# A change to a kernel

A Trainium2 kernel in Tile. Each change is traced through the code before it is run; then its result is given, and at the end why.

## The inputs

From the reference program:

~~~python
D_MODEL = 2048
BATCH = 1
SEQ = 512
DEPTH = 1
CHUNK = 64
Q_BLOCK = 128
HEAD_DIM = 64
D_MIX = D_MODEL
N_GROUPS = 4
GROUP_W = D_MIX // N_GROUPS
SB_HEADS = GROUP_W // HEAD_DIM
SB_WINDOW = 1024
DIFF_HEADS = GROUP_W // (2 * HEAD_DIM)
DIFF_WINDOW = 1024
LRU_BLOCKS = 8
LRU_BW = GROUP_W // LRU_BLOCKS
LRU_C = 8.0
LRU_CONV = 4
SC_CONV = 3
D_FF = 2 * D_MODEL
FFN_CONV = 3
N_BUCKETS = 32
MAX_DISTANCE = 128
N_IN_BLOCKS = 11
IN_COLS = N_IN_BLOCKS * GROUP_W
NORM_EPS = 1e-6
NEG_INF = -1e30
kernel_name = "hybrid_parallel_group_stream_encoder"
_drawn_inputs = setup_inputs
def setup_inputs(seed: int = 0) -> dict:
    key = jax.random.key(seed)
    ks = jax.random.split(key, 17)
    f32 = jnp.float32
    nrm = lambda k, s: jax.random.normal(k, s, dtype=f32)
    u = jax.random.uniform(ks[11], (DEPTH, GROUP_W), dtype=f32, minval=0.9, maxval=0.999)
    a0 = u ** (1.0 / LRU_C)
    return {
        "x": nrm(ks[0], (BATCH, SEQ, D_MODEL)),
        "norm_gains": 1.0 + 0.01 * nrm(ks[1], (DEPTH, 4, D_MODEL)),
        "w_in": nrm(ks[2], (DEPTH, D_MODEL, IN_COLS)) * D_MODEL ** -0.5,
        "w_out": nrm(ks[3], (DEPTH, D_MIX, D_MODEL)) * D_MIX ** -0.5,
        "rel_bias": 0.5 * nrm(ks[4], (N_BUCKETS, DIFF_HEADS)),
        "diff_lambda": 0.1 * nrm(ks[5], (DEPTH, 4, HEAD_DIM)),
        "diff_subln_g": 1.0 + 0.01 * nrm(ks[6], (DEPTH, 2 * HEAD_DIM)),
        "lru_conv_w": nrm(ks[7], (DEPTH, LRU_CONV, GROUP_W)) * LRU_CONV ** -0.5,
        "lru_conv_b": 0.01 * nrm(ks[8], (DEPTH, GROUP_W)),
        "lru_w_gate": nrm(ks[9], (DEPTH, 2, LRU_BLOCKS, LRU_BW, LRU_BW)) * LRU_BW ** -0.5,
        "lru_b_gate": 0.01 * nrm(ks[10], (DEPTH, 2, GROUP_W)),
        "lru_lambda": jnp.log(a0) - jnp.log1p(-a0),
        "sc_conv_w": nrm(ks[12], (DEPTH, SC_CONV, GROUP_W)) * SC_CONV ** -0.5,
        "ffn_w_up": nrm(ks[13], (DEPTH, D_MODEL, 2 * D_FF)) * D_MODEL ** -0.5,
        "ffn_conv_w": nrm(ks[14], (DEPTH, FFN_CONV, 2 * D_FF)) * FFN_CONV ** -0.5,
        "ffn_w_down": nrm(ks[15], (DEPTH, D_FF, D_MODEL)) * D_FF ** -0.5,
    }
def setup_inputs(seed=0):
    import zlib
    import numpy as np
    out = dict(_drawn_inputs(seed))
    spreads = {}
    factors = {'norm_gains': 3.023,
     'diff_subln_g': 64.0,
     'lru_conv_b': 15.893,
     'lru_b_gate': 64.0,
     'diff_lambda': 2.903}
    for name, (base, spread) in spreads.items():
        noise = np.random.default_rng([zlib.crc32(name.encode()), seed]).standard_normal(out[name].shape)
        drawn = base * np.exp(spread * noise) if base else spread * noise
        out[name] = __import__('jax').numpy.asarray(drawn.astype(out[name].dtype))
    for name, factor in factors.items():
        out[name] = (out[name] * factor).astype(out[name].dtype)
    return out
~~~

## The kernel

This version passes the check below.

~~~python
from contextlib import ExitStack
import numpy as np
import concourse.bass as bass
import concourse.tile as tile
from concourse import mybir
from concourse._compat import with_exitstack
F32 = mybir.dt.float32
F32R = mybir.dt.float32r
AF = mybir.ActivationFunctionType
ALU = mybir.AluOpType
PSUM = bass.MemoryType.PSUM
DRAM = bass.MemoryType.DRAM
P = 128
S = 512
D = 2048
KT = D // P
FF = 2 * D
EPS = 1e-6
AHEAD = 1000000
ALL = slice(0, S)
HALVES = (slice(0, S // 2), slice(S // 2, S))
NEG = -1e30
LAM_INIT = 0.8 - 0.6
PC = {}
_n = 0
for _name, _w in (("g", 64), ("lru_w", 16), ("lru_b", 4), ("b_gate", 8), ("lam", 4), ("sc_w", 12),
                  ("ffn_w", 192), ("sub_g", 1), ("dl", 256), ("rel", 4)):
    PC[_name] = _n
    _n += _w
NPAR = _n
CI, CT, C1, CJ, CH = 0, 128, 256, 384, 512
NCON = CH + 640
KB = {0: (0, 512), 1: (512, 384), 3: (896, 128), 2: (1024, 256)}
BANKS = ((0, 512, (0,)), (512, 512, (1, 3)), (1024, 256, (2,)))
@with_exitstack
def trunk(ctx: ExitStack, tc: tile.TileContext, xT, params, consts, wgate, w_in, w_out, w_up, w_dn, out):
    nc = tc.nc
    V, A, G, T = nc.vector, nc.scalar, nc.gpsimd, nc.tensor
    ctx.enter_context(tc.manual_schedule(engines={mybir.EngineType.PE}))
    const = ctx.enter_context(tc.tile_pool(name="const", bufs=1))
    act = ctx.enter_context(tc.tile_pool(name="act", bufs=1))
    wp = ctx.enter_context(tc.tile_pool(name="wp", bufs=3))
    big = ctx.enter_context(tc.tile_pool(name="big", bufs=16))
    dram = ctx.enter_context(tc.tile_pool(name="dram", bufs=1, space=DRAM))
    mm = ctx.enter_context(tc.tile_pool(name="mm", bufs=4, space=PSUM))
    pa = ctx.enter_context(tc.tile_pool(name="pa", bufs=4, space=PSUM))
    def mm_tile():
        return mm.tile([P, S], F32, name="mm")
    def pa_tile():
        return pa.tile([P, S], F32, name="pa")
    par = const.tile([P, NPAR], F32, name="par")
    with tc.high_priority(offset=AHEAD):
        nc.sync.dma_start(out=par[:, 0:64], in_=params[:, 0:64])
    con = const.tile([P, CH], F32, name="con")
    eps = const.tile([P, 1], F32, name="eps")
    V.memset(eps, EPS)
    ident = con[:, CI:CI + P]
    ones = con[:, C1:C1 + P]
    flip = con[:, CJ:CJ + P]
    def pc(name, i=0):
        return par[:, PC[name] + i:PC[name] + i + 1]
    def gain(i, k):
        return pc("g", i * KT + k)
    A.preload_act_table_set("natural_log_exp_and_others")
    def chunk(src, pieces=1):
        with tc.high_priority(offset=AHEAD):
            raw = wp.tile([P, 2, S], F32, name="w_raw")
            hi = wp.tile([P, 2, S], F32R, name="w_hi")
            lo = wp.tile([P, 2, S], F32R, name="w_lo")
            for i in range(pieces):
                sl = slice(2 * i // pieces, 2 * (i + 1) // pieces)
                nc.sync.dma_start(out=raw[:, sl], in_=src[:, sl])
                A.copy(out=hi[:, sl], in_=raw[:, sl])
                V.tensor_tensor(out=lo[:, sl], in0=raw[:, sl], in1=hi[:, sl].bitcast(F32), op=ALU.subtract)
        return hi, lo
    beside = {}
    clock = [0]
    def at(block, fn):
        assert block >= clock[0], (block, clock[0])
        beside.setdefault(block, []).append(fn)
    def tick():
        clock[0] += 1
        for fn in beside.pop(clock[0], ()):
            fn()
    def flush():
        while beside:
            tick()
    def matmul3(ps, sh, sl, mh, ml, first, last):
        T.matmul(ps, lhsT=sh, rhs=mh, start=first, stop=False)
        T.matmul(ps, lhsT=sh, rhs=ml, start=False, stop=False)
        T.matmul(ps, lhsT=sl, rhs=mh, start=False, stop=last)
    def group(chunks, hi, lo, order, evac, pool_tile=mm_tile, ts=ALL, before=None, tokens_out=False):
        n = len(chunks)
        w = ts.stop - ts.start
        pss = [pool_tile()[:, 0:w] for _ in range(4)]
        for c in range(n):
            if before is not None:
                before(c)
            fine = before is not None and c == 0
            wh, wl = chunk(chunks[c], 2 if fine else 1)
            for u, kk in ([(u, kk) for kk in range(2) for u in range(4)] if fine else
                          [(u, kk) for u in range(4) for kk in range(2)]):
                us = slice(u * P, (u + 1) * P)
                k = order[2 * c + kk]
                first, last = c == 0 and kk == 0, c == n - 1 and kk == 1
                if tokens_out:
                    matmul3(pss[u], hi[k][:, us], lo[k][:, us], wh[:, kk], wl[:, kk], first, last)
                else:
                    matmul3(pss[u], wh[:, kk, us], wl[:, kk, us], hi[k][:, ts], lo[k][:, ts], first, last)
                if last:
                    with tc.high_priority(offset=AHEAD):
                        more = evac(u, pss[u])
                    if more is not None:
                        more()
                if kk == 1:
                    tick()
    def split(src, hi, lo, scale=None):
        if scale is None:
            A.copy(out=hi, in_=src)
            V.tensor_tensor(out=lo, in0=src, in1=hi.bitcast(F32), op=ALU.subtract)
        else:
            A.activation(out=hi, in_=src, func=AF.Copy, scale=scale)
            V.scalar_tensor_tensor(out=lo, in0=src, scalar=scale, in1=hi.bitcast(F32),
                                   op0=ALU.mult, op1=ALU.subtract)
    def rstd_of(ss, n, dst, tmp):
        w = dst.shape[-1]
        v = tmp()[:, 0:w]
        V.tensor_scalar(out=v, in0=ss, scalar1=1.0 / n, scalar2=EPS, op0=ALU.mult, op1=ALU.add)
        y = tmp()[:, 0:w]
        A.activation(out=y, in_=ss, func=AF.Ln, scale=1.0 / n, bias=eps)
        A.activation(out=y, in_=y, func=AF.Exp, scale=-0.5)
        V.tensor_tensor(out=v, in0=v, in1=y, op=ALU.mult)
        V.tensor_tensor(out=v, in0=v, in1=y, op=ALU.mult)
        V.tensor_scalar(out=v, in0=v, scalar1=-0.5, scalar2=1.5, op0=ALU.mult, op1=ALU.add)
        V.tensor_tensor(out=dst, in0=v, in1=y, op=ALU.mult)
    held_back = []
    def traced():
        return len(nc.cur_bb.bb.instructions)
    def after_act(mark):
        held_back[:] = [i for i in list(nc.cur_bb.bb.instructions)[mark:] if type(i).__name__ == "InstActivation"]
    def order_act(ins):
        for i in held_back:
            if i.name != ins.ins.name:
                tc.add_manual_dep(ins.ins, i.name, mybir.DependencyInfo(
                    mybir.DependencyClass.NoSync, mybir.DependencyReason.DATA), reason="table sets")
        return ins
    act_h = [act.tile([P, S], F32R, name=f"ah{k}") for k in range(KT)]
    act_l = [act.tile([P, S], F32R, name=f"al{k}") for k in range(KT)]
    natural = list(range(KT))
    y_d = [dram.tile([P, S], F32, name=f"y_d{k}") for k in range(KT)]
    x1_d = [dram.tile([P, 4, S], F32, name=f"x1_d{q}") for q in range(4)]
    f_d = dram.tile([4, 640], F32, name="f_d")
    with ExitStack() as ph:
        t2p = ph.enter_context(tc.tile_pool(name="t2p", bufs=8))
        t5p = ph.enter_context(tc.tile_pool(name="t5p", bufs=6))
        ph1 = ph.enter_context(tc.tile_pool(name="ph1", bufs=1))
        sm = ph.enter_context(tc.tile_pool(name="sm", bufs=4))
        def t2(dt=F32):
            return t2p.tile([P, S], dt, name="t2")
        def t515():
            return t2p.tile([P, 515], F32, name="t515", bufs=2)
        def t5(dt=F32):
            return t5p.tile([P, 1280], dt, name="t5")
        def big_tile(dt=F32):
            return big.tile([P, S], dt, name="big")
        ssum = ph1.tile([P, S], F32, name="ssum")
        def load_x(c):
            with tc.high_priority(offset=AHEAD):
                xr = t5()[:, 0:2 * S].rearrange("p (k t) -> p k t", k=2)
                if c > 0:
                    nc.sync.dma_start(out=xr, in_=xT[2 * c:2 * c + 2].rearrange("k p t -> p k t"))
                for kk in range(2):
                    k = 2 * c + kk
                    if c == 0:
                        nc.sync.dma_start(out=xr[:, kk], in_=xT[k])
                    split(xr[:, kk], act_h[k], act_l[k], gain(0, k))
                for kk in range(2):
                    sq = t2()
                    A.activation(out=sq, in_=xr[:, kk], func=AF.Square)
                    if c + kk == 0:
                        G.tensor_copy(out=ssum, in_=sq)
                    else:
                        G.tensor_tensor(out=ssum, in0=ssum, in1=sq, op=ALU.add)
        wg = ph1.tile([P, 8, P], F32, name="wg")
        tri_r = const.tile([P, P], F32R, name="tri_r")
        ones_r = const.tile([P, P], F32R, name="ones_r")
        rstd0 = ph1.tile([P, S], F32, name="rstd0")
        rstd0q = ph1.tile([P, S], F32, name="rstd0q")
        rcol = ph1.tile([P, 4], F32, name="rcol")
        def load_consts():
            nc.sync.dma_start(out=par[:, 64:NPAR], in_=params[:, 64:NPAR])
            nc.sync.dma_start(out=con, in_=consts[:, 0:CH])
            nc.sync.dma_start(out=wg, in_=wgate)
            A.copy(out=tri_r, in_=con[:, CT:CT + P])
            A.copy(out=ones_r, in_=ones)
        def norm0():
            ps = pa_tile()
            T.matmul(ps, lhsT=ones, rhs=ssum, start=True, stop=True)
            with tc.high_priority(offset=AHEAD):
                rstd_of(ps, D, rstd0, t2)
            V.tensor_scalar(out=rstd0q, in0=rstd0, scalar1=0.125, scalar2=0.0, op0=ALU.mult, op1=ALU.add)
        def norm0_columns():
            ps = pa_tile()
            for tb in range(4):
                T.matmul(ps[:, tb:tb + 1], lhsT=rstd0[:, tb * P:(tb + 1) * P], rhs=ident[:, 0:1],
                         start=True, stop=True)
            V.tensor_copy(out=rcol, in_=ps[:, 0:4])
        def first(c):
            for n in ((0, 1) if c == 0 else (c + 1,) if c < 7 else ()):
                load_x(n)
            if c == 2:
                load_consts()
        at(25, norm0)
        at(50, norm0_columns)
        def in_group(g, evac, order=natural, **kw):
            group([w_in[g, c] for c in range(8)], act_h, act_l, order, evac, **kw)
        def mul_rstd(dst, ps, r=None):
            V.tensor_tensor(out=dst, in0=ps, in1=rstd0 if r is None else r, op=ALU.mult)
        def store_y(k, y):
            nc.sync.dma_start(out=y_d[k], in_=y)
        def lru_group(pair, before=None):
            xs, gs = {}, {}
            def evac(u, ps):
                b = 2 * pair + u // 2
                if u % 2 == 0:
                    xs[b] = t515()
                    V.memset(xs[b][:, 0:3], 0.0)
                    mul_rstd(xs[b][:, 3:515], ps)
                else:
                    gs[b] = big_tile()
                    mul_rstd(gs[b], ps)
            in_group(pair, evac, before=before)
            return xs, gs
        lru0 = lru_group(0, first)
        negb = ph1.tile([P, 8], F32, name="negb")
        V.tensor_scalar(out=negb, in0=par[:, PC["b_gate"]:PC["b_gate"] + 8], scalar1=-1.0, scalar2=0.0,
                        op0=ALU.mult, op1=ALU.add)
        lam_ap = par[:, PC["lam"]:PC["lam"] + 4]
        sp8 = ph1.tile([P, 4], F32, name="sp8")
        nsp8 = ph1.tile([P, 4], F32, name="nsp8")
        la_e = ph1.tile([P, 4], F32, name="la_e")
        la_s = ph1.tile([P, 4], F32, name="la_s")
        la_q = ph1.tile([P, 4], F32, name="la_q")
        la_m = ph1.tile([P, 4], F32, name="la_m")
        V.scalar_tensor_tensor(out=la_e, in0=lam_ap, scalar=-1.0, in1=lam_ap, op0=ALU.mult, op1=ALU.max)
        A.activation(out=la_e, in_=la_e, func=AF.Exp, scale=-1.0)
        V.tensor_scalar(out=la_s, in0=la_e, scalar1=2.0, scalar2=0.0, op0=ALU.add, op1=ALU.add)
        V.reciprocal(out=la_s, in_=la_s)
        V.tensor_tensor(out=la_s, in0=la_s, in1=la_e, op=ALU.mult)
        V.tensor_tensor(out=la_q, in0=la_s, in1=la_s, op=ALU.mult)
        V.memset(la_m, 1.0 / 17)
        for n in (15, 13, 11, 9, 7, 5, 3, 1):
            V.tensor_tensor(out=la_m, in0=la_m, in1=la_q, op=ALU.mult)
            V.tensor_scalar(out=la_m, in0=la_m, scalar1=1.0 / n, scalar2=0.0, op0=ALU.add, op1=ALU.add)
        V.tensor_tensor(out=la_m, in0=la_m, in1=la_s, op=ALU.mult)
        V.tensor_scalar(out=la_e, in0=lam_ap, scalar1=-1.0, scalar2=0.0, op0=ALU.mult, op1=ALU.max)
        V.scalar_tensor_tensor(out=sp8, in0=la_m, scalar=2.0, in1=la_e, op0=ALU.mult, op1=ALU.add)
        V.tensor_scalar(out=sp8, in0=sp8, scalar1=8.0, scalar2=0.0, op0=ALU.mult, op1=ALU.add)
        V.tensor_scalar(out=nsp8, in0=sp8, scalar1=-1.0, scalar2=0.0, op0=ALU.mult, op1=ALU.add)
        lm = ph1.tile([P, 2], F32, name="lm")
        lmp = ph1.tile([P, 128], F32, name="lmp")
        dl = PC["dl"]
        for i in range(2):
            V.tensor_tensor(out=lmp[:, i * 64:(i + 1) * 64], in0=par[:, dl + 128 * i:dl + 128 * i + 64],
                            in1=par[:, dl + 128 * i + 64:dl + 128 * i + 128], op=ALU.mult)
            V.reduce_sum(out=lm[:, i:i + 1], in_=lmp[:, i * 64:(i + 1) * 64], axis=mybir.AxisListType.X)
        A.activation(out=lm, in_=lm, func=AF.Exp)
        lam = ph1.tile([P, 1], F32, name="lam")
        V.scalar_tensor_tensor(out=lam, in0=lm[:, 0:1], scalar=LAM_INIT, in1=lm[:, 1:2],
                               op0=ALU.add, op1=ALU.subtract)
        gsub = ph1.tile([P, 1], F32, name="gsub")
        V.tensor_scalar(out=gsub, in0=pc("sub_g"), scalar1=1.0 - LAM_INIT, scalar2=0.0,
                        op0=ALU.mult, op1=ALU.add)
        def lru(pair, xs, gs):
            t0 = clock[0]
            mark = traced()
            keep = {}
            blocks = (2 * pair, 2 * pair + 1)
            def conv():
                for b in blocks:
                    order_act(A.activation(out=gs[b], in_=gs[b], func=AF.Gelu_apprx_tanh))
                after_act(mark)
                for b in blocks:
                    xb = xs[b]
                    xc = t2()
                    V.tensor_scalar(out=xc, in0=xb[:, 0:512], scalar1=pc("lru_w", 4 * b), scalar2=pc("lru_b", b),
                                    op0=ALU.mult, op1=ALU.add)
                    for j in range(1, 4):
                        V.scalar_tensor_tensor(out=xc, in0=xb[:, j:j + 512], scalar=pc("lru_w", 4 * b + j), in1=xc,
                                               op0=ALU.mult, op1=ALU.add)
                    keep[b] = xc
            def gates(b):
                xc = keep[b]
                sig = []
                for gi in range(2):
                    ps = pa_tile()
                    T.matmul(ps, lhsT=wg[:, gi * 4 + b, :], rhs=xc, start=True, stop=True)
                    e = big_tile()
                    order_act(A.activation(out=e, in_=ps, func=AF.Exp, scale=-1.0,
                                           bias=negb[:, gi * 4 + b:gi * 4 + b + 1]))
                    V.tensor_scalar(out=e, in0=e, scalar1=1.0, scalar2=0.0, op0=ALU.add, op1=ALU.add)
                    V.reciprocal(out=e, in_=e)
                    sig.append(e)
                a = big_tile()
                A.activation(out=a, in_=sig[0], func=AF.Exp, scale=nsp8[:, b:b + 1])
                th = sig[0]
                A.activation(out=th, in_=sig[0], func=AF.Tanh, scale=sp8[:, b:b + 1])
                V.tensor_tensor(out=xc, in0=xc, in1=sig[1], op=ALU.mult)
                a2 = sig[1]
                V.tensor_tensor(out=a2, in0=a, in1=a, op=ALU.mult)
                V.scalar_tensor_tensor(out=a2, in0=a2, scalar=1.0, in1=th, op0=ALU.add, op1=ALU.mult)
                keep[b] = (a, a2, xc)
            def scan():
                after_act(mark)
                for b in blocks:
                    a, a2, xc = keep[b]
                    order_act(A.activation(out=a2, in_=a2, func=AF.Sqrt))
                    V.tensor_tensor(out=xc, in0=xc, in1=a2, op=ALU.mult)
                    V.tensor_tensor_scan(out=a, data0=a, data1=xc, initial=0.0, op0=ALU.mult, op1=ALU.add)
                    y = t2()
                    V.tensor_tensor(out=y, in0=a, in1=gs[b], op=ALU.mult)
                    store_y(8 + b, y)
                after_act(mark)
            at(t0 + 1, conv)
            at(t0 + 9, lambda: gates(blocks[0]))
            at(t0 + 13, lambda: gates(blocks[1]))
            at(t0 + 22, scan)
        lru(0, *lru0)
        lru(1, *lru_group(1))
        TT = [ph1.tile([P, S], F32, name=f"TT{h}") for h in range(4)]
        def bias_values():
            onehot = t5()[0:32, 0:640]
            nc.sync.dma_start(out=onehot, in_=consts[0:32, CH:CH + 640])
            fb = t5()[0:4, 0:640]
            for c0, cw in ((0, 512), (512, 128)):
                ps = pa_tile()
                T.matmul(ps[0:4, 0:cw], lhsT=par[0:32, PC["rel"]:PC["rel"] + 4], rhs=onehot[:, c0:c0 + cw],
                         start=True, stop=True)
                V.tensor_copy(out=fb[:, c0:c0 + cw], in_=ps[0:4, 0:cw])
            nc.sync.dma_start(out=f_d, in_=fb)
        at(clock[0] + 26, bias_values)
        def qk_group(g, dst):
            def evac(u, ps):
                t = big_tile()
                mul_rstd(t, ps, rstd0q if u % 2 == 0 else rstd0)
                dst.setdefault(u // 2, []).append(t)
            in_group(g, evac)
        def v_group(g, dst):
            def evac(u, ps):
                t = big_tile()
                A.activation(out=t, in_=ps, func=AF.Copy, scale=rcol[:, u:u + 1])
                dst.append(t)
            in_group(g, evac, tokens_out=True)
        def stick(t0, pr, e, q, k, vs):
            rows = slice(64 * e, 64 * e + 64)
            h = 2 * pr + e
            st = {}
            def mask(t, kb):
                off = KB[kb][0]
                G.affine_select(out=t[:, off:off + P], in_=t[:, off:off + P], pattern=[[1, P]],
                                compare_op=ALU.is_gt, fill=0.0, base=0, channel_multiplier=-1)
            def logits(bank):
                c0, cw, kbs = BANKS[bank]
                if not st:
                    for n in ("na", "sp", "ls"):
                        st[n] = t5()
                    st["sh"], st["sl"] = t5(F32R), t5(F32R)
                na, sp, ls, sh, sl = (st[n] for n in ("na", "sp", "ls", "sh", "sl"))
                z = pa_tile()
                for kb in kbs:
                    off, w = KB[kb]
                    T.matmul(z[:, off - c0:off - c0 + w], lhsT=k[rows, kb * P:(kb + 1) * P],
                             rhs=q[rows, kb * P:512], start=kb == kbs[0], stop=kb == kbs[-1])
                cs = slice(c0, c0 + cw)
                with tc.issue_after(pre[0].ins):
                    A.activation(out=na[:, cs], in_=z[:, 0:cw], func=AF.Abs)
                    A.activation(out=na[:, cs], in_=na[:, cs], func=AF.Exp, scale=-1.0)
                    A.activation(out=na[:, cs], in_=na[:, cs], func=AF.Ln, bias=1.0)
                V.scalar_tensor_tensor(out=sp[:, cs], in0=z[:, 0:cw], scalar=0.0, in1=na[:, cs],
                                       op0=ALU.max, op1=ALU.add)
                for kb in kbs:
                    mask(sp, kb)
                V.scalar_tensor_tensor(out=ls[:, cs], in0=z[:, 0:cw], scalar=0.0, in1=na[:, cs],
                                       op0=ALU.min, op1=ALU.subtract)
                A.copy(out=sh[:, cs], in_=sp[:, cs])
                V.tensor_tensor(out=sl[:, cs], in0=sp[:, cs], in1=sh[:, cs].bitcast(F32), op=ALU.subtract)
            def sums(bank):
                c0, cw, kbs = BANKS[bank]
                cum = pa_tile()
                todo = []
                for kb in kbs:
                    off, w = KB[kb]
                    for part in (st["sh"], st["sl"]):
                        todo.append((off - c0, w, tri_r, part[:, off:off + w]))
                        for k2 in range(kb + 1, 4):
                            o2, w2 = KB[k2]
                            todo.append((off - c0 + w - w2, w2, ones_r, part[:, o2:o2 + w2]))
                for n, (o0, w, stat, mv) in enumerate(todo):
                    T.matmul(cum[:, o0:o0 + w], lhsT=stat, rhs=mv, start=n == 0, stop=n == len(todo) - 1)
                ls = st["ls"][:, c0:c0 + cw]
                V.tensor_tensor(out=ls, in0=ls, in1=cum[:, 0:cw], op=ALU.subtract)
                with tc.issue_after(pre[0].ins):
                    A.activation(out=ls, in_=ls, func=AF.Exp)
                for kb in kbs:
                    mask(st["ls"], kb)
            def values():
                o = pa_tile()
                for kb in range(4):
                    off, w = KB[kb]
                    T.matmul(o[rows, kb * P:512], lhsT=vs[kb][:, 64 * h:64 * h + 64],
                             rhs=st["ls"][:, off:off + w], start=kb == 0, stop=kb == 3)
                if e == 0:
                    ys[pr] = t2()
                A.copy(out=ys[pr][rows], in_=o[rows])
                if e == 1:
                    store_y(pr, ys.pop(pr))
            for n, bank in enumerate((1, 2, 0)):
                at(t0 + n, lambda bank=bank: logits(bank))
            for n, bank in enumerate((2, 1, 0)):
                at(t0 + 7 + n, lambda bank=bank: sums(bank))
            at(t0 + 13, values)
        pre = []
        def preload():
            pre.append(order_act(A.preload_act_table_set("natural_log_exp_and_others")))
        at(clock[0] + 26, preload)
        ys, vs = {}, []
        v_group(2, vs)
        t0 = 0
        for g, prs in ((3, (0, 1)), (4, (2, 3))):
            qk = {}
            qk_group(g, qk)
            t0 = max(t0, clock[0] + 2)
            for i, pr in enumerate(prs):
                for e in range(2):
                    stick(t0, pr, e, qk[i][0], qk[i][1], vs)
                    t0 += 12
        hks = {}
        def bias_load(h):
            hks[h] = t2()
            fv = f_d[h:h + 1, 0:1]
            nc.sync.dma_start(out=hks[h], in_=bass.AP(fv.tensor, fv.offset, [[1, P], [1, S]]))
        def bias_flip(h):
            ps = pa_tile()
            T.matmul(ps, lhsT=flip, rhs=hks.pop(h), start=True, stop=True)
            V.tensor_copy(out=TT[h], in_=ps)
            V.memset(TT[h][0:64, 448:512], NEG)
        def diff(t0, h, q, k, vd):
            st = {}
            def probs(i):
                w = P * (i + 1)
                p, rs = [], []
                for m in range(2):
                    rows = slice(64 * m, 64 * m + 64)
                    lg = pa_tile()
                    T.matmul(lg[:, 0:w], lhsT=q[rows, i * P:(i + 1) * P], rhs=k[rows, 0:w], start=True, stop=True)
                    pt = t2()
                    mx = sm.tile([P, 4], F32, name="mx")
                    V.tensor_tensor_reduce(out=pt[:, 0:w], in0=lg[:, 0:w], in1=TT[h][:, 512 - w:512], scale=1.0,
                                           scalar=-3.0e38, op0=ALU.add, op1=ALU.max, accum_out=mx[:, 0:1])
                    V.tensor_scalar(out=mx[:, 1:2], in0=mx[:, 0:1], scalar1=-1.0, scalar2=0.0,
                                    op0=ALU.mult, op1=ALU.add)
                    with tc.issue_after(pre[0].ins):
                        A.activation(out=pt[:, 0:w], in_=pt[:, 0:w], func=AF.Exp, bias=mx[:, 1:2],
                                     accum_out=mx[:, 2:3])
                    V.reciprocal(out=mx[:, 3:4], in_=mx[:, 2:3])
                    p.append(pt)
                    rs.append(mx)
                V.tensor_tensor(out=rs[1][:, 3:4], in0=rs[1][:, 3:4], in1=lam, op=ALU.mult)
                V.tensor_scalar(out=p[1][:, 0:w], in0=p[1][:, 0:w], scalar1=rs[1][:, 3:4], scalar2=0.0,
                                op0=ALU.mult, op1=ALU.add)
                V.scalar_tensor_tensor(out=p[0][:, 0:w], in0=p[0][:, 0:w], scalar=rs[0][:, 3:4], in1=p[1][:, 0:w],
                                       op0=ALU.mult, op1=ALU.subtract)
                st["p", i] = p[0]
            def flips(i):
                w = P * (i + 1)
                ps = pa_tile()
                for kb in range(i + 1):
                    T.transpose(out=ps[:, kb * P:(kb + 1) * P], in_=st["p", i][:, kb * P:(kb + 1) * P], identity=ident)
                st["at", i] = t2()
                A.copy(out=st["at", i][:, 0:w], in_=ps[:, 0:w])
            def values(i):
                if i == 0:
                    st["o"] = pa_tile()
                for kb in range(i + 1):
                    T.matmul(st["o"][:, i * P:(i + 1) * P], lhsT=vd[kb][:, h * P:(h + 1) * P],
                             rhs=st["at", i][:, kb * P:(kb + 1) * P], start=kb == 0, stop=kb == i)
                if i == 3:
                    st["ot"], st["sq"] = t2(), t2()
                    A.copy(out=st["ot"], in_=st["o"])
                    A.activation(out=st["sq"], in_=st["o"], func=AF.Square)
            def norm():
                ps = pa_tile()
                T.matmul(ps, lhsT=ones, rhs=st["sq"], start=True, stop=True)
                with tc.issue_after(pre[0].ins):
                    rstd_of(ps, P, st["sq"], t2)
                V.scalar_tensor_tensor(out=st["ot"], in0=st["ot"], scalar=gsub, in1=st["sq"],
                                       op0=ALU.mult, op1=ALU.mult)
                store_y(4 + h, st["ot"])
            for i in range(4):
                at(t0 + 7 * i, lambda i=i: probs(i))
                at(t0 + 7 * i + 8, lambda i=i: flips(i))
                at(t0 + 7 * i + 12, lambda i=i: values(i))
            at(t0 + 36, norm)
        for h in range(4):
            at(clock[0] + 4 + 2 * h, lambda h=h: bias_load(h))
            at(clock[0] + 14 + 2 * h, lambda h=h: bias_flip(h))
        vd = []
        v_group(5, vd)
        for g, hs in ((6, (0, 1)), (7, (2, 3))):
            qk = {}
            qk_group(g, qk)
            t0 = max(t0, clock[0] + 2)
            for i, h in enumerate(hs):
                diff(t0, h, qk[i][0], qk[i][1], vd)
                t0 += 28
        sc, y_sc = {}, {}
        def sc_done(b):
            cb, xb, bb = sc[("c", b)], sc[("x", b)], sc[("b", b)]
            V.tensor_tensor(out=cb[:, 3:515], in0=cb[:, 3:515], in1=xb, op=ALU.mult)
            t = t2()
            V.tensor_scalar(out=t, in0=cb[:, 1:513], scalar1=pc("sc_w", 3 * b), scalar2=0.0,
                            op0=ALU.mult, op1=ALU.add)
            for j in (1, 2):
                V.scalar_tensor_tensor(out=t, in0=cb[:, 1 + j:513 + j], scalar=pc("sc_w", 3 * b + j), in1=t,
                                       op0=ALU.mult, op1=ALU.add)
            V.tensor_tensor(out=bb, in0=t, in1=bb, op=ALU.mult)
            y_sc[12 + b] = bb
        for gi, units in enumerate(SC_ORDER):
            def evac(u, ps, units=units):
                kind, b = units[u]
                if kind == "c":
                    t = t515()
                    V.memset(t[:, 0:3], 0.0)
                    mul_rstd(t[:, 3:515], ps)
                else:
                    t = big_tile()
                    mul_rstd(t, ps)
                sc[(kind, b)] = t
            in_group(8 + gi, evac, Y_ORDER if gi == 2 else natural)
            done = [b for b in range(4) if all((kd, b) in sc for kd in "cxb")]
            for b in done:
                sc_done(b)
                for kd in "cxb":
                    sc.pop((kd, b))
        assert not beside
        with tc.high_priority(offset=AHEAD):
            for k in Y_ORDER:
                if k in y_sc:
                    yr = y_sc[k]
                elif k % 2 == 0:
                    pair = t5()
                    for kk in range(2):
                        nc.sync.dma_start(out=pair[:, kk * S:(kk + 1) * S], in_=y_d[k + kk])
                    yr = pair[:, 0:S]
                else:
                    yr = pair[:, S:2 * S]
                split(yr, act_h[k], act_l[k])
    with ExitStack() as ph:
        t2p = ph.enter_context(tc.tile_pool(name="t2f", bufs=8))
        ffp = ph.enter_context(tc.tile_pool(name="ffp", bufs=2))
        ph2 = ph.enter_context(tc.tile_pool(name="ph2", bufs=1))
        def t2(dt=F32):
            return t2p.tile([P, S], dt, name="f2")
        def t1(dt=F32):
            return t2p.tile([P, S // 2], dt, name="f1", bufs=3)
        class SumSq:
            def __init__(self, tag="q2", bufs=4, direct=1):
                self.n, self.tag, self.bufs, self.direct, self.last = 0, tag, bufs, direct, []
                self.acc = ph2.tile([P, S // 2], F32, name="ss", bufs=4)
            def add(self, src):
                sq = t2p.tile([P, S // 2], F32, name=self.tag, bufs=self.bufs)
                A.activation(out=sq, in_=src, func=AF.Square)
                if self.n == 0:
                    self.first = sq
                elif self.n < KT - self.direct:
                    G.tensor_tensor(out=self.acc, in0=self.first if self.n == 1 else self.acc, in1=sq, op=ALU.add)
                else:
                    self.last.append(sq)
                self.n += 1
                return self.n == KT
            def rstd(self, dst):
                ps = pa_tile()[:, 0:S // 2]
                terms = [self.acc] + self.last
                for n, t in enumerate(terms):
                    T.matmul(ps, lhsT=ones, rhs=t, start=n == 0, stop=n == len(terms) - 1)
                with tc.high_priority(offset=AHEAD):
                    rstd_of(ps, D, dst, t1)
        rstd1 = ph2.tile([P, S], F32, name="rstd1")
        rstd2 = ph2.tile([P, S], F32, name="rstd2")
        rstd3 = ph2.tile([P, S], F32, name="rstd3")
        ss1 = [SumSq("q1", 4), SumSq("q1", 4)]
        mg = {}
        xs = [ffp.tile([P, 4, S], F32, name="gh" if q % 2 == 0 else "gl") for q in range(4)]
        for q in range(4):
            nc.sync.dma_start(out=xs[q], in_=xT[4 * q:4 * q + 4].rearrange("k p t -> p k t"))
        def residual(hf):
            ts = HALVES[hf]
            ss1[hf].rstd(rstd1[:, ts])
            ss2 = SumSq()
            for k in range(KT):
                x1 = xs[k // 4][:, k % 4, ts]
                m = mg[k][:, ts]
                V.tensor_tensor(out=m, in0=m, in1=rstd1[:, ts], op=ALU.mult)
                V.tensor_tensor(out=x1, in0=x1, in1=m, op=ALU.add)
                split(x1, act_h[k][:, ts], act_l[k][:, ts], gain(2, k))
            for k in range(KT):
                ss2.add(xs[k // 4][:, k % 4, ts])
            at(clock[0] + 72, lambda: ss2.rstd(rstd2[:, ts]))
            if hf == 1:
                for q in range(4):
                    nc.sync.dma_start(out=x1_d[q], in_=xs[q])
        def out_group(g, hfs, ts, pool_tile):
            def evac(u, ps):
                k = 4 * g + u
                if k not in mg:
                    mg[k] = big.tile([P, S], F32, name="big")
                A.activation(out=mg[k][:, ts], in_=ps, func=AF.Copy, scale=gain(1, k))
                for hf in hfs:
                    if ss1[hf].add(ps if len(hfs) == 1 else ps[:, HALVES[hf]]):
                        at(clock[0] + 4, lambda: residual(hf))
            group([w_out[g, c] for c in range(8)], act_h, act_l, Y_ORDER, evac, pool_tile, ts)
        for g in range(2):
            out_group(g, (0, 1), ALL, mm_tile)
        for hf in range(2):
            for g in range(2, 4):
                out_group(g, (hf,), HALVES[hf], mm_tile if g == 2 else pa_tile)
        NJ = FF // S
        Gs = {}
        def up(j):
            ub, conv = {}, {}
            def evac(half, u, ps, ts):
                if ts.start == 0:
                    ub[half, u] = ffp.tile([P, 514], F32, name="ub", bufs=8)
                    V.memset(ub[half, u][:, 0:2], 0.0)
                t = ub[half, u]
                V.tensor_tensor(out=t[:, 2 + ts.start:2 + ts.stop], in0=ps, in1=rstd2[:, ts], op=ALU.mult)
                return (lambda: conv_glu(half, u)) if ts.stop == S else None
            def conv_glu(half, u):
                t = ub[half, u]
                ch = 3 * (half * 32 + 4 * j + u)
                y = t2()
                V.tensor_scalar(out=y, in0=t[:, 0:512], scalar1=pc("ffn_w", ch), scalar2=0.0,
                                op0=ALU.mult, op1=ALU.add)
                for i in (1, 2):
                    V.scalar_tensor_tensor(out=y, in0=t[:, i:i + 512], scalar=pc("ffn_w", ch + i), in1=y,
                                           op0=ALU.mult, op1=ALU.add)
                if half == 0:
                    mark = traced()
                    A.activation(out=y, in_=y, func=AF.Gelu_apprx_tanh)
                    after_act(mark)
                    conv[u] = y
                else:
                    V.tensor_tensor(out=y, in0=y, in1=conv[u], op=ALU.mult)
                    split(y, gh[:, u], gl[:, u])
            gh = ffp.tile([P, 4, S], F32R, name="gh")
            gl = ffp.tile([P, 4, S], F32R, name="gl")
            for ts in (HALVES if j == 0 else (ALL,)):
                for half in range(2):
                    group([w_up[8 * half + j, c] for c in range(8)], act_h, act_l, natural,
                          lambda u, ps, half=half, ts=ts: evac(half, u, ps, ts),
                          mm_tile if half == 0 else pa_tile, ts)
            Gs[j] = ([gh[:, i] for i in range(4)], [gl[:, i] for i in range(4)])
        acc = [None] * KT
        ss3 = [SumSq(), SumSq("q1", 4, 4)]
        def down_group(j, g, ts, hf=None):
            def evac(u, ps):
                k = 4 * g + u
                if j == 0:
                    acc[k] = big.tile([P, S], F32, name="big")
                    A.copy(out=acc[k], in_=ps)
                else:
                    V.tensor_tensor(out=acc[k][:, ts], in0=acc[k][:, ts], in1=ps, op=ALU.add)
                return (lambda: squares(hf, k)) if hf is not None else None
            def squares(hf, k):
                if ss3[hf].add(acc[k][:, ts]):
                    at(clock[0] + 4, lambda: finish(hf))
            gh, gl = Gs[j]
            group([w_dn[j, g, c] for c in range(2)], gh, gl, [0, 1, 2, 3], evac,
                  mm_tile if g % 2 == 0 else pa_tile, ts)
        def finish(hf):
            ts = HALVES[hf]
            ss3[hf].rstd(rstd3[:, ts])
            for k in range(KT):
                if k % 2 == 0:
                    o = t2().rearrange("p (k t) -> p k t", k=2)
                t = acc[k][:, ts]
                V.scalar_tensor_tensor(out=t, in0=t, scalar=gain(3, k), in1=rstd3[:, ts],
                                       op0=ALU.mult, op1=ALU.mult)
                (G if hf == 1 and k % 8 < 5 else V).tensor_tensor(out=o[:, k % 2], in0=t, in1=x1s[k][:, ts],
                                                                  op=ALU.add)
                if k % 2 == 1:
                    nc.sync.dma_start(out=out[hf, k // 2], in_=o)
        up(0)
        for j in range(NJ - 1):
            up(j + 1)
            for g in range(4):
                down_group(j, g, ALL)
        x1s = [act.tile([P, S], F32, name=f"ah{k}") for k in range(KT)]
        for k in range(KT):
            nc.sync.dma_start(out=x1s[k], in_=x1_d[k // 4][:, k % 4])
        order_act(A.preload_act_table_set("natural_log_exp_and_others"))
        for hf in range(2):
            for g in range(4):
                down_group(NJ - 1, g, HALVES[hf], hf)
        flush()
Y_ORDER = [8, 9, 10, 11, 0, 1, 2, 3, 4, 5, 6, 7, 12, 13, 14, 15]
SC_ORDER = (
    (("c", 0), ("x", 0), ("b", 0), ("c", 1)),
    (("x", 1), ("b", 1), ("c", 2), ("x", 2)),
    (("b", 2), ("c", 3), ("x", 3), ("b", 3)),
)
def _buckets():
    starts = [(-1200, 15), (-90, 14), (-63, 13), (-45, 12), (-31, 11), (-22, 10), (-15, 9), (-11, 8)]
    starts += [(-i, i) for i in range(7, 0, -1)] + [(0, 0)] + [(i, 16 + i) for i in range(1, 8)]
    starts += [(8, 24), (12, 25), (16, 26), (23, 27), (32, 28), (46, 29), (64, 30), (91, 31)]
    rel = np.arange(-511, 129)
    out = np.zeros(rel.shape, np.int64)
    for first, b in starts:
        out[rel >= first] = b
    return out
def _constants():
    c = np.zeros((P, NCON), np.float32)
    i = np.arange(P)
    c[i, CI + i] = 1.0
    c[:, CT:CT + P] = i[:, None] > i[None, :]
    c[:, C1:C1 + P] = 1.0
    c[i, CJ + P - 1 - i] = 1.0
    b = _buckets()
    c[b, CH + np.arange(640)] = 1.0
    return c
def _chunks(w, groups):
    k, n = w.shape
    w4 = w.reshape(k // 256, 2, P, n // P, P)
    return np.ascontiguousarray(
        np.stack([w4[:, :, :, list(g), :].transpose(0, 2, 1, 3, 4).reshape(k // 256, P, 2, 512) for g in groups]))
def _layout(x, norm_gains, w_in, w_out, rel_bias, diff_lambda, diff_subln_g, lru_conv_w, lru_conv_b,
            lru_w_gate, lru_b_gate, lru_lambda, sc_conv_w, ffn_w_up, ffn_conv_w, ffn_w_down):
    cols = lambda a: np.asarray(a).reshape(-1, P).T
    par = np.zeros((P, NPAR), np.float32)
    def put(name, a):
        par[:a.shape[0], PC[name]:PC[name] + a.shape[1]] = a
    put("g", np.concatenate([cols(norm_gains[0, i]) for i in range(4)], axis=1))
    taps = lambda w: w.T.reshape(-1, P, w.shape[0]).transpose(1, 0, 2).reshape(P, -1)
    put("lru_w", taps(lru_conv_w[0]))
    put("lru_b", cols(lru_conv_b[0]))
    put("b_gate", np.concatenate([cols(lru_b_gate[0, i]) for i in range(2)], axis=1))
    put("lam", cols(lru_lambda[0]))
    put("sc_w", taps(sc_conv_w[0]))
    put("ffn_w", taps(ffn_conv_w[0]))
    put("sub_g", diff_subln_g[0].reshape(P, 1))
    put("dl", np.broadcast_to(diff_lambda[0].reshape(1, 256), (P, 256)))
    put("rel", rel_bias)
    wg = np.zeros((P, 8, P), np.float32)
    for g in range(2):
        for n in range(8):
            r = 64 * (n % 2)
            wg[r:r + 64, g * 4 + n // 2, r:r + 64] = lru_w_gate[0, g, n]
    B = {n: 4 * i for i, n in enumerate(("sq", "sk", "sv", "dq", "dk", "dv", "lx", "lg", "b", "c", "x"))}
    two = lambda p, q, i: (B[p] + i, B[q] + i, B[p] + i + 1, B[q] + i + 1)
    four = lambda p: tuple(B[p] + i for i in range(4))
    groups = [two("lx", "lg", 0), two("lx", "lg", 2), four("sv"), two("sq", "sk", 0), two("sq", "sk", 2),
              four("dv"), two("dq", "dk", 0), two("dq", "dk", 2)]
    groups += [tuple(B[kd] + b for kd, b in u) for u in SC_ORDER]
    win = _chunks(w_in[0], groups)
    y_pairs = [k // 2 for k in Y_ORDER[::2]]
    win[10] = win[10][y_pairs]
    nat = lambda n: [tuple(range(4 * i, 4 * i + 4)) for i in range(n)]
    dn = _chunks(ffn_w_down[0], nat(4))
    return {
        "xT": np.ascontiguousarray(x[0].T).reshape(KT, P, S),
        "params": par,
        "consts": _constants(),
        "wgate": wg,
        "w_in": win,
        "w_out": np.ascontiguousarray(_chunks(w_out[0], nat(4))[:, y_pairs]),
        "w_up": _chunks(ffn_w_up[0], nat(16)),
        "w_dn": np.ascontiguousarray(dn.reshape(4, 8, 2, P, 2, 512).transpose(1, 0, 2, 3, 4, 5)),
    }
def kernel(**inputs):
    import concourse.bacc as bacc
    from concourse.bass_utils import run_bass_kernel_spmd
    named = _layout(**{k: np.asarray(v) for k, v in inputs.items()})
    nc = bacc.Bacc("TRN2", target_bir_lowering=False, num_devices=1, dynamic_dma_scratch_size=1024)
    arrays, args = {}, []
    for name, a in named.items():
        arrays[f"in_{name}_dram"] = a
        args.append(nc.dram_tensor(f"in_{name}_dram", a.shape, mybir.dt.from_np(a.dtype), kind="ExternalInput").ap())
    args.append(nc.dram_tensor("out_0_dram", (2, KT // 2, P, 2, S // 2), F32, kind="ExternalOutput").ap())
    with tile.TileContext(nc) as tc:
        trunk(tc, *args)
    r = run_bass_kernel_spmd(nc, [arrays], core_ids=[0])
    got = r.results[0]["out_0_dram"]
    return np.ascontiguousarray(got.transpose(0, 4, 1, 3, 2)).reshape(1, S, D)
~~~

## The check

Each version is built for the chip and then run in the instruction-level simulator with its race detector on. The run must end, and the outputs must be finite and agree with the reference within bounds. A version can fail by a data race, a semaphore race, a deadlock, NaN or inf, wrong values, a read of memory that it has not written, or a refusal by the build. The simulator fills memory that was never written with NaN and refuses most reads of bytes that still belong to an earlier tile. Tile gives a tile its slot at its first write; tiles of one tag take their slots in the order in which the code first writes them, while other ready work may be reordered; a deadlock over slots is found when the kernel is built.

## Change 1, to the kernel above

~~~diff
--- before.py
+++ after.py
@@ -339,19 +339,47 @@
                 V.tensor_copy(out=fb[:, c0:c0 + cw], in_=ps[0:4, 0:cw])
             nc.sync.dma_start(out=f_d, in_=fb)
         at(clock[0] + 26, bias_values)
+        LOW, HIGH = slice(0, 64), slice(64, 128)
+        class Scores:
+            def query(self, ps):
+                f = t2()
+                mul_rstd(f, ps, rstd0q)
+                return lambda: self.split_query(f)
+            def split_query(self, f):
+                self.qs = [big_tile(F32R) for _ in range(2)]
+                for t, own, other in zip(self.qs, (LOW, HIGH), (HIGH, LOW)):
+                    A.copy(out=t[own], in_=f[own])
+                    V.tensor_tensor(out=t[other], in0=f[own], in1=t[own].bitcast(F32), op=ALU.subtract)
+            def key(self, ps):
+                f = t2()
+                mul_rstd(f, ps)
+                return lambda: self.split_key(f)
+            def split_key(self, f):
+                self.kh = [big_tile(F32R) for _ in range(2)]
+                self.kl = big_tile(F32R)
+                for t, own, other in zip(self.kh, (LOW, HIGH), (HIGH, LOW)):
+                    A.copy(out=t[own], in_=f[own])
+                    A.copy(out=t[other], in_=f[own])
+                    V.tensor_tensor(out=self.kl[own], in0=f[own], in1=t[own].bitcast(F32), op=ALU.subtract)
+            def transposed(self, z, e, ks, ts, first, last):
+                own = (LOW, HIGH)[e]
+                T.matmul(z, lhsT=self.kh[e][:, ks], rhs=self.qs[e][:, ts], start=first, stop=False)
+                T.matmul(z, lhsT=self.kl[own, ks], rhs=self.qs[e][own, ts], start=False, stop=last)
+            def straight(self, z, e, ts, ks):
+                own = (LOW, HIGH)[e]
+                T.matmul(z, lhsT=self.qs[e][:, ts], rhs=self.kh[e][:, ks], start=True, stop=False)
+                T.matmul(z, lhsT=self.qs[e][own, ts], rhs=self.kl[own, ks], start=False, stop=True)
         def qk_group(g, dst):
             def evac(u, ps):
-                t = big_tile()
-                mul_rstd(t, ps, rstd0q if u % 2 == 0 else rstd0)
-                dst.setdefault(u // 2, []).append(t)
+                return (dst[u // 2].query if u % 2 == 0 else dst[u // 2].key)(ps)
             in_group(g, evac)
         def v_group(g, dst):
             def evac(u, ps):
-                t = big_tile()
+                t = ph1.tile([P, S], F32, name="v", bufs=4)
                 A.activation(out=t, in_=ps, func=AF.Copy, scale=rcol[:, u:u + 1])
                 dst.append(t)
             in_group(g, evac, tokens_out=True)
-        def stick(t0, pr, e, q, k, vs):
+        def stick(t0, pr, e, qk, vs):
             rows = slice(64 * e, 64 * e + 64)
             h = 2 * pr + e
             st = {}
@@ -369,8 +397,8 @@
                 z = pa_tile()
                 for kb in kbs:
                     off, w = KB[kb]
-                    T.matmul(z[:, off - c0:off - c0 + w], lhsT=k[rows, kb * P:(kb + 1) * P],
-                             rhs=q[rows, kb * P:512], start=kb == kbs[0], stop=kb == kbs[-1])
+                    qk.transposed(z[:, off - c0:off - c0 + w], e, slice(kb * P, (kb + 1) * P), slice(kb * P, 512),
+                                  kb == kbs[0], kb == kbs[-1])
                 cs = slice(c0, c0 + cw)
                 with tc.issue_after(pre[0].ins):
                     A.activation(out=na[:, cs], in_=z[:, 0:cw], func=AF.Abs)
@@ -427,12 +455,12 @@
         v_group(2, vs)
         t0 = 0
         for g, prs in ((3, (0, 1)), (4, (2, 3))):
-            qk = {}
+            qk = (Scores(), Scores())
             qk_group(g, qk)
             t0 = max(t0, clock[0] + 2)
             for i, pr in enumerate(prs):
                 for e in range(2):
-                    stick(t0, pr, e, qk[i][0], qk[i][1], vs)
+                    stick(t0, pr, e, qk[i], vs)
                     t0 += 12
         hks = {}
         def bias_load(h):
@@ -444,15 +472,14 @@
             T.matmul(ps, lhsT=flip, rhs=hks.pop(h), start=True, stop=True)
             V.tensor_copy(out=TT[h], in_=ps)
             V.memset(TT[h][0:64, 448:512], NEG)
-        def diff(t0, h, q, k, vd):
+        def diff(t0, h, qk, vd):
             st = {}
             def probs(i):
                 w = P * (i + 1)
                 p, rs = [], []
                 for m in range(2):
-                    rows = slice(64 * m, 64 * m + 64)
                     lg = pa_tile()
-                    T.matmul(lg[:, 0:w], lhsT=q[rows, i * P:(i + 1) * P], rhs=k[rows, 0:w], start=True, stop=True)
+                    qk.straight(lg[:, 0:w], m, slice(i * P, (i + 1) * P), slice(0, w))
                     pt = t2()
                     mx = sm.tile([P, 4], F32, name="mx")
                     V.tensor_tensor_reduce(out=pt[:, 0:w], in0=lg[:, 0:w], in1=TT[h][:, 512 - w:512], scale=1.0,
@@ -507,11 +534,11 @@
         vd = []
         v_group(5, vd)
         for g, hs in ((6, (0, 1)), (7, (2, 3))):
-            qk = {}
+            qk = (Scores(), Scores())
             qk_group(g, qk)
             t0 = max(t0, clock[0] + 2)
             for i, h in enumerate(hs):
-                diff(t0, h, qk[i][0], qk[i][1], vd)
+                diff(t0, h, qk[i], vd)
                 t0 += 28
         sc, y_sc = {}, {}
         def sc_done(b):
~~~

### Trace

1. The hunks, in order.
 - Hunk 1 adds `LOW`, `HIGH` and class `Scores`. It uses f32 `t2()` temporaries and five `big` F32R tiles per instance: `qs` ×2, `kh` ×2, `kl`.
 - `qk_group` now calls `query`/`key` and returns a closure for the splits.
 - `v_group` moves its tile from `big` to `ph1.tile(..., name="v", bufs=4)`.
 - `stick` and `diff` take `qk`. Each score matmul becomes two, one with K=128 and one with K=64, into the same `pa` bank.
 - The `qk = {}` dicts become `(Scores(), Scores())` for groups 3, 4, 6 and 7.

2. Is the arithmetic right? For e=0, `qs[0]` holds hi(q) in rows 0–63 and q−hi in rows 64–127. `kh[0]` holds hi(k) in both halves. The K=128 product is kh·qh + kh·ql. The second matmul adds kl·qh over rows 0–63. For e=1 the halves swap, and `kl[HIGH]` comes from `f[HIGH]` minus `t[HIGH]`. Only kl·ql is dropped. The scale 0.125 stays in `rstd0q`, and `u % 2 == 0` still selects the query. The values are sound.

3. Are the operands legal? `V.tensor_tensor(out=t[other], in0=f[own], in1=t[own]...)` has both SBUF inputs starting at partition 0, or both at 64, which is the same quadrant, so the quadrant hang described in the Trainium skill, "VectorE: DVE Perf Modes", does not arise. Outputs start at partition 64 or 0. Both matmul operands are F32R, and both start at the same partition. Each half of `qs`, `kh` and `kl` is written in the split loops before any `stick` or `diff` is registered.

4. Are the PSUM flags right? In `transposed` for bank 1, kbs is (1, 3). The first matmul, kb=1, has start=True and stop=False. Its kl partner has start=False and stop=False. For kb=3, the columns 384:512 of the bank get start=False; their bits are clear because kb=1's start=True cleared the whole bank's and kb=1 wrote only columns 0:384, so the first write overwrites while the partner accumulates. The last partner has stop=True. In `straight`, a single region is opened and closed. No second start falls inside an open group.

5. Does SBUF space hold? The change adds 4×2048 = 8192 bytes in phase one. The shared pools take about 137 KiB: const 5.3, act 64, wp 36, big 32. Phase one adds t2 16, t515 about 4, t5 30, ph1 about 19 and v 8, giving roughly 214 KiB. Phase two holds 27 KiB in t2f, about 49 in ffp and about 10 in ph2, giving about 223 KiB, and it passes already. Phase one stays some 8 KiB below that, so space closes.

6. The clock is needed for slot lifetimes. Each `in_group` ticks 8×4 = 32 times: lru 0–32 and 32–64, `v_group(2)` 64–96, group 3 96–128, group 4 128–160, `v_group(5)` 160–192, group 6 192–224, group 7 224–256. After group 3, t0 = 130, so the sticks start at 130, 142, 154 and 166. After group 4, t0 = max(178, 162) = 178, so they start at 178, 190, 202 and 214.

7. Do 16 `big` slots hold ten tiles per group?
 - Group 3 writes ten near clock 124–128, after the lru scan at 86 freed its own.
 - Group 4 writes ten at 156–159. The first `Scores` was last read at 142+2 = 144, so five old plus ten new make 15.
 - Group 6 writes at 220–223. Group 4's last logits run at 216, so all are free.
 - Group 7 writes at 252–255. The first diff (t0 = 226) ends `probs` at 247, again giving 15.
 - The diffs of group 7 start at 282 and 310. Shortconv tiles come at 284 and later: ten plus two, then five plus five or so.

 The `big` tag closes.

8. Do four `v` slots hold? `vs` takes four at clock 92–95. `vd` asks for four under the same name in the same pool at 188–191, from `t = ph1.tile([P, S], F32, name="v", bufs=4)`. The readers of `vs` are `lhsT=vs[kb][:, 64 * h:64 * h + 64]` in `values`, placed by `at(t0 + 13, values)`. For the second four sticks these come at 191, 203, 215 and 227. Every one of the four tiles is read for kb 0..3 in each. So at clock 188 all four slots still have readers at 191, 203, 215 and 227 to come, and none is released.

9. Could the `vd` write simply be delayed until 227? The evacuation is `A.activation(out=t, in_=ps, ...)`, which reads an `mm` PSUM tile, and `mm` has bufs=4. `v_group(5)` uses all four: `pss = [pool_tile()[:, 0:w] for _ in range(4)]`. Group 6 takes four more `mm` tiles, first written by its first matmul just after clock 192. That matmul needs `v_group(5)`'s u=0 bank, free only once the activation into `vd[0]` has read it.

10. Could PE run the later `values` first? `tc.manual_schedule(engines={mybir.EngineType.PE})` keeps PE in the written order. The `values` matmuls at 203, 215 and 227 stand after group 6's first matmul. The cycle is therefore:
 - group 6's first matmul waits for the `mm` slot;
 - the slot waits for the activation into `vd[0]`;
 - that activation waits for the `v` slot of a `vs` tile;
 - that slot waits for `values` at 227;
 - that `values` waits on PE behind group 6's first matmul.

 No other engine's reordering breaks it, as every link is a slot or PE order.

11. Did the earlier layout avoid this for a reason in the code? There `vs`, two sets of four q/k tiles and `vd` came to 16 at most in `big`, so `vd` never had to wait for `vs`. Moving both generations to four private slots removed that.

12. The remaining places, briefly. Each `t2()` temporary `f` is read only by its own splits, called right after evacuation through `more()`, so it frees without PE. Its allocation may wait on older `t2` tiles, but eight slots rotate there. In `diff`, `vd` readers would be correct if the tiles could be written.

13. Weighing: arithmetic, operand rules, accumulation flags, `big` occupancy and space close. The `v` tag does not. Its cycle is present on every schedule and is met when slots are assigned at build, before any simulated run. The forecast is a deadlock over slots between `vs`, `vd` and the `mm` banks.

Verdict before the run: it deadlocks (chance of passing: 3 in 100).

### Result

The version deadlocked.

~~~text
DeadlockException: Deadlock detected!
Tile t515_4222 (needed by I-4223, InstMemset from kernel.py::560) is waiting for a slot of tag 't515' (without tag= or offset=, a tile's tag is its name) of pool 't2p' (bufs=2); all of that tag's slots are held by t515_3766, t515_3799.
Tile v_2432 (needed by I-2433, InstActivation from kernel.py::379) is waiting for a slot of tag 'v' (without tag= or offset=, a tile's tag is its name) of pool 'ph1' (bufs=4); all of that tag's slots are held by v_1194, v_1202, v_1210, v_1218.
Tile mm_2506 (needed by I-2516, InstMatmult from kernel.py::89) is waiting for a slot of tag 'mm' (without tag= or offset=, a tile's tag is its name) of pool 'mm' (bufs=4); all of that tag's slots are held by mm_1987, mm_1988, mm_1989, mm_1990.
Tile w_hi_2682 (needed by I-2685, InstTensorCopy from kernel.py::73) is waiting for a slot of tag 'w_hi' (without tag= or offset=, a tile's tag is its name) of pool 'wp' (bufs=3); all of that tag's slots are held by w_hi_2511, w_hi_2541, w_hi_2604.
Tile w_raw_2852 (needed by I-2855, InstDMACopy from kernel.py::72) is waiting for a slot of tag 'w_raw' (without tag= or offset=, a tile's tag is its name) of pool 'wp' (bufs=3); all of that tag's slots are held by w_raw_2681, w_raw_2711, w_raw_2774.
If the tiles on a line above must be live at the same time, raise bufs= for their tag or give some of them another tag.
  line 816, in kernel: with tile.TileContext(nc) as tc:
~~~

## Trying a fix

Steps 8 to 10 of the trace found it: v_2432, the activation at line 379, is `vd[0]`; v_1194 to v_1218 are `vs`; mm_2506 is group 6's first bank behind mm_1987 to mm_1990. The t515, w_hi and w_raw lines follow from it. Both generations need slots.

~~~diff
--- before.py
+++ after.py
@@ -376,5 +376,5 @@
         def v_group(g, dst):
             def evac(u, ps):
-                t = ph1.tile([P, S], F32, name="v", bufs=4)
+                t = ph1.tile([P, S], F32, name="v", bufs=8)
                 A.activation(out=t, in_=ps, func=AF.Copy, scale=rcol[:, u:u + 1])
                 dst.append(t)
~~~

Eight slots hold four `vs` and four `vd` tiles, so no activation waits for the `values` at 227. The patch adds 8192 bytes: phase one comes to about 227616 bytes per partition with 32-byte padding, against about 227840 in phase two, which already fits. That margin of 224 bytes is the main risk. Tag `big` still peaks at 15 of 16, and each `t2` temporary `f` frees without PE. Chance of passing: 87 in 100.

The patched version passed the check.

The run confirms that eight `v` slots break the ring, that 8192 more bytes fit, and that the score arithmetic stays within bounds; the patched version was not run on a chip. It does not confirm the byte totals or the peak of 15 in `big`. That peak is phase one's only: in phase two the 16 tiles of `mg`, and later the 16 of `acc`, take all 16 slots, as in the first kernel. The patch cures the fault. It gives up only space: no order is added and every part of the change stays. No other place needs mending.

## Why change 1 failed

The deciding rule is that a slot stays held until the last reader of its tile is done; it comes from the message and the code. In the first kernel the shared `big` tag protected these lines: at 188 `vs`, group 4's q/k and `vd` came to 12 of 16 slots, so `vd` did not have to wait for `vs`.

On a chip. The build stops while the instructions are being ordered, so no program exists and nothing reaches a chip.

The trace in hindsight. The forecast was right, and by the real cause. Step 8 decided it by counting four held slots with readers still to come; steps 9 and 10 closed the ring through `mm` and PE order. Their counts, the ticks of step 6 and the 8192 added bytes of step 5 recount as stated. Step 12 rested partly on a guess that the eight `t2` slots rotate; the patched version was built with the same `t2` lines, so they close no ring there. The values and matmul flags of steps 2 and 4 were not reached in the failing version; the patched version ran them unchanged and passed in the simulator. Step 11's bound of 16 holds: group 3's q/k tiles are last read at 168, so 12 are live at 188.

To carry over. When tiles move from a wide shared tag to a private one, count both generations against `bufs` at the second one's first write. If the old readers sit on a manually ordered PE queue, check whether an earlier matmul there needs a PSUM bank that only the new write frees.
